# A change to a kernel

A Trainium2 kernel in raw Bass. Each change is traced through the code before it is run; then its result is given, and at the end why.

## The inputs

From the reference program:

~~~python
D_MODEL = 1024
BATCH = 1
SEQ = 512
DEPTH = 1
HEAD_DIM = 64
A_HEADS = 8
A_KV_HEADS = 2
A_WINDOW = 128
B_HEADS = 8
B_KV_GROUPS = 2
CMP_BLOCK = 32
CMP_STRIDE = 16
CMP_HIDDEN = 256
SLC_BLOCK = 64
SLC_TOPK = 16
NSA_WINDOW = 512
NUM_BUCKETS = 32
MAX_DISTANCE = 128
D_FF = 2816
CONV_WIDTH = 3
Q_BLOCK = 128
EPS = 1e-6
NEG = -1e30
BIG = 1e30
A_Q_DIM = A_HEADS * HEAD_DIM
A_KV_DIM = A_KV_HEADS * HEAD_DIM
B_Q_DIM = B_HEADS * HEAD_DIM
B_KV_DIM = B_KV_GROUPS * HEAD_DIM
B_GATE_DIM = 3 * B_HEADS
IN_SPLITS = (A_Q_DIM, A_KV_DIM, A_KV_DIM, B_Q_DIM, B_KV_DIM, B_KV_DIM, B_KV_DIM, B_KV_DIM, B_KV_DIM, B_KV_DIM, B_GATE_DIM, D_MODEL, D_MODEL)
IN_DIM = sum(IN_SPLITS)
IN_OFFSETS = tuple(int(o) for o in np.cumsum(IN_SPLITS)[:-1])
MEM_TOKENS = 256
ROPE_THETA = 10000.0
RMS_EPS = 1e-6
NEG_INF = -1e30
MLA_HEADS = 8
Q_LORA = 256
KV_LORA = 128
MLA_NOPE = 64
MLA_ROPE = 32
MLA_QK = MLA_NOPE + MLA_ROPE
MLA_V = 64
MLA_W = MLA_HEADS * MLA_V
DIFF_HEADS = 4
DIFF_D = 32
def setup_inputs(seed=0):
    out = dict(first_inputs(seed))
    for name, value in second_inputs(seed + 1).items():
        if name != "x":
            out[name + "_2"] = value
    return out
def setup_inputs(seed=0):
    import zlib
    import numpy as np
    out = dict(_drawn_inputs(seed))
    spreads = {}
    factors = {'norm_mix': 8.0,
     'attn_sinks': 8.0,
     'cmp_pos_k': 8.0,
     'norm_ffn': 3.42,
     'conv_b': 6.588,
     'norm_g_2': 8.0,
     'mla_q_norm_g_2': 8.0,
     'mla_kv_norm_g_2': 8.0,
     'mla_qn_g_2': 8.0,
     'mla_kn_g_2': 8.0,
     'diff_qn_g_2': 8.0,
     'diff_kn_g_2': 8.0,
     'diff_lambda_2': 3.683,
     'diff_subln_g_2': 8.0,
     'mem_norm_g_2': 8.0,
     'mem_qn_g_2': 8.0,
     'mem_kn_g_2': 8.0}
    for name, (base, spread) in spreads.items():
        noise = np.random.default_rng([zlib.crc32(name.encode()), seed]).standard_normal(out[name].shape)
        drawn = base * np.exp(spread * noise) if base else spread * noise
        out[name] = __import__('jax').numpy.asarray(drawn.astype(out[name].dtype))
    for name, factor in factors.items():
        out[name] = (out[name] * factor).astype(out[name].dtype)
    return out
~~~

## The kernel

This version passes the check below. Parts that the changes do not touch are left out, as marked.

~~~python
import math
import numpy as np
import concourse.bass as bass
from concourse import mybir
F = mybir.dt.float32
R = mybir.dt.float32r
I32 = mybir.dt.int32
ALU = mybir.AluOpType
ACT = mybir.ActivationFunctionType
AX = mybir.AxisListType
P = 128
SEQ = 512
# ... lines 13 to 23 left out
EPS = 1e-6
# ... lines 25 to 65 left out
class Chain:
    def __init__(self, eng, sem):
        self.eng, self.sem, self.n = eng, sem, 0
    def link(self, ins):
        self.n += 1
        ins.then_inc(self.sem, 1)
        self.eng.wait_ge(self.sem, self.n)
def build(nc, t, out):
    from contextlib import ExitStack
    ctx = ExitStack()
    with ctx:
        def sb(name, shape, dt=F):
            return ctx.enter_context(nc.sbuf_tensor(name, shape, dt))
        def sem(name):
            return ctx.enter_context(nc.semaphore(name))
# ... lines 81 to 84 left out
        with nc.sbuf_tensor("FX", [P, 8, SEQ], F) as FX:
            pass
        FXR = sb("FXR", [P, 8, SEQ], R)
        r_keep = nc.dram_tensor("r_keep", [P, SEQ], F, kind="Internal").ap()
# ... lines 89 to 101 left out
        PB = sb("PB", [P, 7 * SEQ])
# ... lines 103 to 105 left out
        BONE = sb("BONE", [P, P])
# ... lines 107 to 114 left out
        SS = sb("SS", [P, 64])
# ... lines 116 to 119 left out
        PS = ctx.enter_context(nc.psum_tensor("PS", [P, 8, SEQ], F))
# ... lines 121 to 129 left out
        YT, YSQ = PB[:, 5 * SEQ:6 * SEQ], PB[:, 6 * SEQ:7 * SEQ]
        W2 = YT.rearrange("p (w h n) -> p w h n", w=2, h=2)
        def hi(tile):
            return BHI[:, tile, :] if tile < 24 else HHI[:, tile - 24, :] if tile < 32 else XR[:, 2 * (tile - 32), :]
        def lo(tile):
            return BLO[:, tile, :] if tile < 24 else HLO[:, tile - 24, :] if tile < 32 else XR[:, 2 * (tile - 32) + 1, :]
# ... lines 136 to 144 left out
        def col(name, j=0):
            return CL[:, COL[name] + j:COL[name] + j + 1]
# ... lines 147 to 162 left out
        r_fin, r_out, r_in = sem("r_fin"), sem("r_out"), sem("r_in")
# ... lines 164 to 183 left out
        y_out, stored = sem("y_out"), sem("stored")
        stacked = [sem(f"stacked{h}") for h in range(4)]
        paired = [sem(f"paired{h}") for h in range(4)]
        diag = sem("diag")
        x_fin, x_out, x_in, m_tok = sem("x_fin"), sem("x_out"), sem("x_in"), sem("m_tok")
# ... lines 189 to 198 stand in the diff
                        place=CAUSAL["place"] + [(2, 256 + 32 * q_) for q_ in range(4)], groups=[[1, 4, 5, 6, 7], [0, 2], [3]])
        WINDOW = dict(spans=[(0, 128), (0, 256), (128, 256), (256, 256)],
                      place=[(0, 0), (0, 128), (1, 0), (1, 256)], groups=[[0, 1], [2, 3]])
        MEMORY = dict(spans=[(0, 256)] * 4, place=[(0, 0), (0, 256), (1, 0), (1, 256)], groups=[[0, 1], [2, 3]])
# ... lines 203 to 213 left out
        def turned_slot(name, m):
            if name != "ab":
                return GROUP[name][1][m["n"] % 2]
            return PT_AB[m["i"] % 2] if m["i"] else 18
# ... lines 218 to 225 left out
        def halves(m):
            own = m["rows"].start
# ... lines 228 to 232 left out
        ab = []
        heads = [(0, r, g) for r in range(4) for g in range(2)] + [(1, r, g) for r in range(4) for g in range(2)]
        for y, (blk, r, g) in enumerate(heads):
            rows = slice(g * DH, g * DH + DH)
            base = dict(qs=part(g, 4 * blk + r), y=y, rows=rows, ytile=4 * blk + r, bank=6 + y % 2, bias=y, h=4 * g + r, scale=DH ** -0.5)
            if blk == 0:
                ab.append(dict(base, kind="bias", ks=[part(w, K_AT[8][g]) for w in (0, 1)], v=vtok(0, g),
                               nkb=4, kb=window_kb, b0=[128, 0, 0, 0], sink=True, first=True, last=True, **WINDOW))
            else:
                for b, tile in ((1, 9), (2, 10)):
                    ab.append(dict(base, kind="bias", ks=[part(w, K_AT[tile][g]) for w in (0, 1)],
                                   v=vtok(b, g), nkb=4, kb=causal_kb,
                                   b0=[384 - 128 * q_ for q_ in range(4)], gate=12 * g + 3 * r + b,
                                   first=b == 1, last=b == 2, **(WITH_CMP if b == 1 else CAUSAL)))
                ab[-2].update(cmp=12 * g + 3 * r, kcs=[part(w, 22)[:, KC + 32 * g:KC + 32 * g + 32] for w in (0, 1)])
        DQ, DK, DV, MQ, MK, MV, Y_DM, Y_MEM, PT_DM, CQ, CKV = 20, 8, 10, 12, 22, 23, 20, 12, (0, 1280), (16, 15), 14
# ... lines 249 to 251 left out
        dm = []
        for h in range(4):
            for m in range(2):
                dv = whole(DV, 2).rearrange("p (t n) -> p t n", t=NT)
                dm.append(dict(kind="bias", h=h, stack=STACK[h][2 * m:2 * m + 2],
                               v=lambda kb, h=h, dv=dv: dv[:, kb, (h // 2) * P:(h // 2 + 1) * P],
                               nkb=4, kb=causal_kb, b0=[384 - 128 * q_ for q_ in range(4)], scale=32 ** -0.5,
                               y=h, rows=slice(64 * (h % 2), 64 * (h % 2) + 64), ytile=Y_DM + h // 2, ztile=4 + h // 2,
                               bank=6 + h % 2, first=m == 1, last=m == 1, mode=("hold", "sub")[m], diff=True, **CAUSAL))
        for h in range(4):
            rows = slice(64 * (h % 2), 64 * (h % 2) + 64)
            mv = whole(MV).rearrange("p (t n) -> p t n", t=2)
            dm.append(dict(kind="bias", b0=[0, 0, 0, 0], h=h, pair=(lo(24 + h), lo(28 + h)),
                           v=lambda kb, h=h, mv=mv: mv[:, kb, (h // 2) * P:(h // 2 + 1) * P],
                           nkb=2, kb=lambda kb: (0, SEQ), scale=64 ** -0.5, y=4 + h, rows=rows,
                           ytile=Y_MEM + h // 2, ztile=6 + h // 2, bank=6 + h % 2, first=True, last=True, **MEMORY))
        mla = []
        for h in range(NH):
            mla.append(dict(kind="bias", q=[part(w, LQ + h)[0:96] for w in (0, 1)],
                            k=[part(w, LK[h])[0:96] for w in (0, 1)],
                            v=lambda kb, h=h: whole(LV[kb])[:, (h // 2) * P:(h // 2 + 1) * P],
                            nkb=4, kb=causal_kb, b0=[384 - 128 * q_ for q_ in range(4)], scale=96 ** -0.5,
# ... lines 274 to 281 stand in the diff
            for i, m in enumerate(maps):
                m["g0"], m["t0"] = ng, nt
                m["s_free"], m["t_free"] = [], []
                for g, qs in enumerate(m["groups"]):
                    b = m["place"][qs[0]][0]
                    m["s_free"].append(s_bank.get(b))
# ... lines 288 to 293 left out
                m["g1"], m["t1"] = ng, nt
                m["n0"] = m["t0"] if maps is ab else m["t0"] - len([n for n in maps[:i] if "latent" in n or "pair" in n])
                m["i"], m["prev"] = i, maps[i - 1]
                m["slot"] = i % 3 if maps is LATE else (i + 2) % 3 if i >= 9 else i % 2
                m["held"] = [n for n in maps[:i] if n["slot"] == m["slot"]][-1:]
                m["prev2"] = max([n["t1"] for n in maps[:i] if n["slot"] == m["slot"]], default=0)
# ... lines 300 to 306 stand in the diff
                    m["p"].append(at)
                    at += nk
        for m in LATE:
            m["pack"] = True
        GROUP = {"ab": (ab, PT_AB), "late": (LATE, PT_DM)}
        def diff_tile(maps, i):
            if 0 <= i < len(maps) and maps[i].get("diff") and maps[i]["last"] and maps[i]["h"] % 2:
                return maps[i]["h"] // 2
# ... lines 315 to 321 stand in the diff
            if m["slot"] == 2:
                return X[:, 4:8, :].rearrange("p a b -> p (a b)")[:, 0:1280]
# ... lines 324 to 351 left out
        def late(g, tiles, kpart, bank, tb):
# ... lines 353 to 364 left out
        SQUARES_OF = [n for n, h in enumerate(HEADS) if not h["mla"]]
# ... lines 366 to 400 left out
        def turned_block(m, pt, kb):
            q0, q1 = m["kb"](kb)
            if "pack" not in m:
                return BF[:, pt + kb, :]
            at = pt + packed(m, kb, q0 // P)
            return PACK[:, at:at + q1 - q0]
# ... lines 407 to 419 left out
        def _(sp):
# ... lines 421 to 424 left out
            sp.dma_start(RW[:, :], bass.AP(t["rows"].tensor, 0, [[0, P], [1, NROW]])).then_inc(ld_small, 16)
# ... lines 426 to 469 left out
            def stack_heads():
                sp.wait_ge(unit_used, UNIT["wout2"] - 1)
                for h in range(1, 4):
                    if h == 3:
                        sp.wait_ge(unit_used, UNIT["wout2"])
                        sp.wait_ge(ATT["late"]["scores"], mla[2]["g1"])
                    for m in range(2):
                        stack_part(h, m)
            def pair_heads():
                sp.wait_ge(h_lo, 8)
                sp.wait_ge(ATT["late"]["scores"], dm[3]["g1"])
                for h in range(4):
                    rows = slice(64 * (h % 2), 64 * (h % 2) + 64)
                    for w in range(2):
                        sp.dma_start(lo(24 + h)[64 * w:64 * w + 64, :].bitcast(F), part(w, MQ + h // 2)[rows, :].bitcast(F)).then_inc(paired[h], 16)
                sp.wait_ge(ATT["late"]["scores"], dm[5]["g1"])
# ... lines 486 to 506 left out
        def _(pool):
# ... lines 508 to 517 left out
            pool.memset(BONE[0:64, 0:64], 1.0).then_inc(consts, 1)
            pool.wait_ge(consts, 3)
            pool.memset(BONE[64:128, 64:128], 1.0).then_inc(consts, 1)
# ... lines 521 to 534 left out
            def widest(m):
                pool.wait_ge(ATT["late"]["normed"], m["n0"] + 1)
# ... lines 537 to 557 left out
                if h % 2:
                    low_halves(at, at + 1)
                    at += 1
# ... lines 561 to 566 stand in the diff
                    if m["i"] < 2:
                        low_halves(UNIT["wout2"] + m["i"], UNIT["wout2"] + m["i"] + 1)
                elif m.get("mode") == "hold":
# ... lines 570 to 574 left out
                elif "pair" in m:
                    pool.wait_ge(ATT["late"]["normed"], m["n0"] + 1)
                    for q in m["groups"][1]:
# ... lines 578 to 583 stand in the diff
            chain = Chain(act, act_step)
            def stream(c, n=0, i=0):
                if isinstance(c, int) and n == 0 and c >= NPOS:
# ... lines 587 to 590 left out
                act.activation(WHI[:, c % 2, :], RAW[:, c % 2, :], ACT.Copy).then_inc(split_hi, 1)
            def used(c, n=0, i=0):
                act.wait_ge(unit_used, (c + 1) + n * i)
            def norm_tile(k, i, s, done=None):
# ... lines 595 to 601 left out
                act.activation(tile_at(HHI, i, s), x, ACT.Copy, scale=gain_at(NORM_GAIN[k], i, s)).then_inc(n_hi, 1)
                for m in range(per):
                    act.activation(SQ[(n + m) % 2], x, ACT.Square, scale=gain_at("g_final", i, s) if m else 1.0).then_inc(n_sq, 1)
# ... lines 605 to 614 left out
            for kt in range(KT):
                if kt % 2 == 0:
                    act.wait_ge(ld_x[kt // 2], 16)
                act.activation(HHI[:, kt, :], X[:, kt, :], ACT.Copy, scale=col("g_mix", kt)).then_inc(n_hi, 1)
            stream(1)
            for kt in range(KT):
# ... lines 621 to 629 left out
                act.activation(SQ[kt % 2], X[:, kt, :], ACT.Square).then_inc(n_sq, 1)
# ... lines 631 to 638 left out
            for c in range(13):
                if c != 1:
                    stream(u + (c + 3 if c else 4))
                if c < 11:
                    act.wait_ge(scaled, c + 1)
                    ps = PS[:, c % 4, :]
                    if c < 8:
                        act.activation(hi(c)[0:64, :], ps[0:64, :], ACT.Copy)
                        act.activation(lo(c)[64:128, :], ps[64:128, :], ACT.Copy).then_inc(proj_hi, 1)
# ... lines 648 to 670 left out
            for tk in range(NT):
                act.activation(V_TOK[:, tk, :], PS[:, 4 + tk, 0:384], ACT.Copy, scale=RT[:, tk:tk + 1]).then_inc(v_hi, 1)
# ... lines 673 to 682 left out
            act.activation(FX[0:64, 6, :], PS[64:128, 2, :], ACT.Copy).then_inc(cmp_half, 1)
            act.wait_ge(cmp_sum, 1)
            act.activation(FX[0:64, 6, :], FX[0:64, 7, :], ACT.Gelu_apprx_tanh).then_inc(gelu_done, 1)
            def attention(name):
# ... lines 687 to 700 stand in the diff
                        pt = turned_slot(name, m)
                        for g, qs in enumerate(m["groups"]):
                            act.wait_ge(A["turned"], m["t0"] + g + 1)
                            for q in [q for q in qs if q <= 4]:
                                for to, src in turned_aps(m, pt, q):
                                    ins = act.activation(to, src, ACT.Copy)
                            ins.then_inc(A["p_hi"], 1)
                    if name == "ab" and i == 1:
                        act.wait_ge(gelu_t, 1)
                        act.activation(FX[:, 7, 0:256], PS[:, 2, 0:256], ACT.Copy).then_inc(gelu_copied, 1)
# ... lines 711 to 717 left out
                    if name == "ab" and i == LATE_K:
                        act.wait_ge(A["scores"], ab[8]["g0"])
# ... lines 720 to 723 left out
                    if i + 1 < len(maps):
                        m = maps[i + 1]
                        for g, qs in enumerate(m["groups"]):
                            act.wait_ge(A["biased"], m["g0"] + g + 1)
# ... lines 728 to 738 left out
                        if name == "late" and i == 0:
                            stream(UNIT["wout2"])
                            tanh_gate(5)
                            for tk in range(NT):
# ... lines 743 to 746 left out
                                act.activation(whole(LV[tk]), PS[:, (4, 5, 6, 7)[tk], :], ACT.Copy).then_inc(vm_hi, 1)
                        if name == "late" and i == 1:
                            stream(UNIT["wout2"] + 1)
                        if name == "late" and i == mla[6]["i"]:
                            act.wait_ge(A["scores"], maps[i]["g0"])
                            act.dma_start(X[:, 0:4, :], x_keep[:, 0:4, :]).then_inc(x_in, 16)
# ... lines 753 to 759 stand in the diff
                            act.wait_ge(A["biased"], m["g0"])
                            bias_load(m["bias"] + 1)
                    if name == "ab" and 0 <= i - 2 < len(maps) and maps[i - 2]["last"]:
                        m = maps[i - 2]
                        rows, yt = m["rows"], hi(m["ytile"])
                        act.wait_ge(A["pv"], m["n"])
                        for half, qs in halves(m):
                            ins = act.activation(blocks_of(yt[rows, :], qs), blocks_of(PS[half:half + DH, m["bank"], :], qs), ACT.Copy)
                        ins.then_inc(A["y_hi"], 1)
                    if name == "ab":
                        for u in fills(i - 1):
                            stream(ga_unit(u) + 2)
                    if name == "ab" and UA_FILL.get(i - 1, 0) % 2:
                        stream(UNIT["ua"] + UA_FILL[i - 1] // 2 + 2)
                    if name == "ab" and 0 <= i - 7 < 2 * NH and i % 2:
                        gate_a((i - 7) // 2)
# ... lines 776 to 795 stand in the diff
                s = j % 2
                for e in range(2):
# ... lines 798 to 805 left out
                for e in range(2):
                    act.wait_ge(merge_dve, 6 * j + 3 + e)
                    act.activation(hi(14 + 2 * j + e), FX[:, 4 + 2 * e + s, :], ACT.Copy).then_inc(merge_act, 1)
# ... lines 809 to 812 left out
            def tanh_gate(z):
# ... lines 814 to 816 left out
                act.activation(YT, FX[:, z, :], ACT.Tanh).then_inc(z_tanh, 1)
# ... lines 818 to 828 left out
            def ffn(i):
                for s in range(2):
# ... lines 831 to 846 left out
                    act.activation(dst, FX[:, 6 + s, :], ACT.Copy).then_inc(ffn_act, 1)
# ... lines 848 to 865 left out
            def square_free(k):
                at = SQUARES_OF.index(k)
                if at:
                    last = SQUARES_OF[at - 1]
                    act.wait_ge(h_nrm if HEADS[last]["rope"] else h_rin, last + 1)
            def head_square(k):
# ... lines 872 to 876 left out
                act.activation(scratch(k)[0][:, 0:n], tok[:, 0:n], ACT.Square).then_inc(h_sq, 1)
                if "v" in h:
# ... lines 879 to 881 left out
                    act.activation(v, src, ACT.Copy).then_inc(h_v, 1)
            def head_root(k):
                act.wait_ge(h_rin, k + 1)
                n = 16 if HEADS[k]["mla"] else 64
                act.activation(SS[:, 0:n], SS[:, 0:n], ACT.Sqrt).then_inc(h_rs, 1)
# ... lines 887 to 1023 left out
        def _(dve):
            chain = Chain(dve, dve_step)
# ... lines 1026 to 1072 left out
            def low_from_psum(dst_lo, dst_hi, src):
                return dve.tensor_tensor(dst_lo, src, dst_hi.bitcast(F), ALU.subtract)
            for c in range(11):
# ... lines 1076 to 1080 left out
                ps = PS[:, c % 4, :]
# ... lines 1082 to 1116 left out
            dve.tensor_tensor(FX[0:64, 7, :], PS[0:64, 2, :], FX[0:64, 6, :], ALU.add).then_inc(cmp_sum, 1)
            def biased(A, m):
# ... lines 1119 to 1123 left out
                if m["prev2"]:
                    dve.wait_ge(A["turned"], m["prev2"])
# ... lines 1126 to 1130 left out
                for g, qs in enumerate(m["groups"]):
# ... lines 1132 to 1144 left out
                    ins.then_inc(A["biased"], 1)
            def normed(A, m):
# ... lines 1147 to 1152 left out
                if m.get("mode") == "hold":
                    dve.reciprocal(stat(m, WT), stat(m, SUM)).then_inc(first_sums, 1)
# ... lines 1155 to 1184 left out
            def attention(name):
                maps, pts = GROUP[name]
                A = ATT[name]
                for i in range(-1, len(maps) + 3):
# ... lines 1189 to 1203 left out
                    if name == "ab" and i == 2:
                        dve.wait_ge(cmp_hi, 1)
                        for g in range(2):
                            rows, kc = slice(64 * g, 64 * g + 64), slice(KC + 32 * g, KC + 32 * g + 32)
                            for half in (slice(0, 64), slice(64, 128)):
                                low_from_psum(lo(22)[half, kc], hi(22)[rows, kc], PS[rows, 2, 32 * g:32 * g + 32])
# ... lines 1210 to 1228 stand in the diff
                        dve.wait_ge(A["y_hi"], m["y"] + 1)
                        for half, qs in halves(m):
                            ins = low_from_psum(blocks_of(yl[rows, :], qs), blocks_of(yh[rows, :], qs),
                                                blocks_of(PS[half:half + DH, m["bank"], :], qs))
                        ins.then_inc(A["y_lo"], 1)
# ... lines 1234 to 1245 left out
                    if name == "ab" and i - 1 in UA_FILL:
# ... lines 1247 to 1251 left out
                        dve.wait_ge(ga_sig, n + 1)
                        dve.scalar_tensor_tensor(out=X[:, n, :], in0=X[:, n, :], scalar=1.0, in1=PS[:, ua_bank(n), :],
                                                 op0=ALU.add, op1=ALU.mult).then_inc(ua_done, 1)
# ... lines 1255 to 1276 stand in the diff
                ang = COS[:, :, 0:16]
                link(dve.tensor_tensor(ang, KR[:, :, 0:1].broadcast_to([P, NT, 16]),
                                       row("inv", 16)[:, None, :].broadcast_to([P, NT, 16]), ALU.mult))
                magic = 1.5 * 2.0 ** 23
                c1, c2, c3 = 6.28125, float(np.float32(2 * math.pi - 6.28125)), 0.0
                c3 = 2 * math.pi - c1 - c2
                for n, dst, shift in ((1, COS, 0.25), (2, SIN, 0.0)):
# ... lines 1284 to 1291 left out
                    if n == 2:
                        dve.memset(SS[:, :], 1.0).then_inc(ang_ready, 1)
            for j in range(4):
# ... lines 1295 to 1310 left out
                for e in range(2):
                    dve.wait_ge(merge_dve, 6 * j + 1 + e)
                    dve.scalar_tensor_tensor(out=FX[:, 4 + 2 * e + s, :], in0=X[:, 2 * j + e, :], scalar=0.5,
                                             in1=FX[:, 4 + 2 * e + s, :], op0=ALU.mult, op1=ALU.add).then_inc(merge_dve, 1)
                for e in range(2):
                    dve.wait_ge(merge_act, 4 * j + 3 + e)
                    n = 14 + 2 * j + e
                    low_from_psum(lo(n), hi(n), FX[:, 4 + 2 * e + s, :]).then_inc(merge_dve, 1)
            def residual(name, per, done, k=None):
                def one(i):
                    for s in range(2):
                        dve.wait_ge(unit_used, UNIT[name] + 2 * per * i + per * (s + 1))
                        x = tile_at(X, i, s)
                        dve.tensor_tensor(x, PS[:, s, :], x, ALU.add).then_inc(done, 1)
# ... lines 1325 to 1336 left out
            def ffn(i):
                for s in range(2):
# ... lines 1339 to 1342 left out
                    for tap in (1, 0):
                        for e in range(2):
# ... lines 1345 to 1352 left out
                            dve.scalar_tensor_tensor(out=y, in0=PS[:, 2 * e + s, 0:SEQ - sh], scalar=cv[:, tap:tap + 1],
                                                     in1=y, op0=ALU.mult, op1=ALU.add).then_inc(ffn_dve, 1)
# ... lines 1355 to 1361 left out
                    low_from_psum(l_, h_, FX[:, 6 + s, :]).then_inc(ffn_dve, 1)
# ... lines 1363 to 1372 left out
            def down_add(i, s):
# ... lines 1374 to 1376 left out
                dve.tensor_tensor(x, PS[:, s, :], x, ALU.add).then_inc(x2_done, 1)
# ... lines 1378 to 1380 left out
            def head_norm(k):
# ... lines 1382 to 1385 left out
                dve.wait_ge(h_sq, 1 + len([n for n in HEADS[:k] if not n["mla"]]))
# ... lines 1387 to 1606 left out
        def _(pe):
# ... lines 1608 to 1738 left out
            def turn(A, m):
                pr = prob(m)
                for g, qs in enumerate(m["groups"]):
                    if "pair" in m and g == 1:
                        pe.wait_ge(mem_half, m["h"] + 1)
                    elif "latent" in m and g == 2:
                        pe.wait_ge(wide_last, 1 + len([n for n in LATE[:m["i"]] if "latent" in n]))
                    else:
                        pe.wait_ge(A["normed"], m["n0"] + g + 1)
                    if m["t_free"][g]:
                        pe.wait_ge(A["p_hi"], m["t_free"][g])
                    elif "bias" in m:
                        pe.wait_ge(ga_done, 1 if m.get("sink") else 8)
                    for q in qs:
                        if q >= 4:
                            if q == 4:
                                ins = pe.transpose(PS[:, 5, 256:384], prob_cmp(m), IDN[:, :])
                            continue
                        (b, o), (k0, nk) = m["place"][q], m["spans"][q]
                        for j in range(nk // P):
# ... lines 1759 to 1797 stand in the diff
                            ins = pe.matmul(blocks_of(PS[half:half + DH, m["bank"], :], seen), m["v"](kb),
                                            blocks_of(turned_block(m, pt, kb), seen), start=m["first"] and kb == 0,
                                            stop=m["last"] and kb == m["nkb"] - 1, skip_group_check=True)
                if "cmp" in m:
                    own = m["rows"].start
# ... lines 1803 to 1806 left out
                ins.then_inc(A["pv"], 1)
            def attention(name):
                maps, pts = GROUP[name]
                A = ATT[name]
                for i in range(0 if name == "late" else -2, len(maps) + 2):
                    if name == "late" and i == 0:
                        scores(A, maps[2])
                        pe.wait_ge(scaled, SCALED["z"] + 8)
# ... lines 1815 to 1833 stand in the diff
                        turn(A, maps[i])
                    if name == "ab":
                        up_a(A, i)
                    if name == "ab":
                        for u in FILL.get(i, []):
                            gate_a(u)
                    if name == "ab" and i in (0, 1):
                        compressed(i)
                    if diff_tile(maps, i - 3) is not None:
# ... lines 1843 to 1853 stand in the diff
                    if name == "ab" and i == len(maps):
                        gate_b(0, 1)
            def gate_b(j, e):
                unit_T(UNIT["merge"] + 3 * j + e, 4 * (j % 2) + e, H).then_inc(unit_used, 1)
            def up_a(A, i):
                if i in UA_FILL:
                    n = UA_FILL[i]
                    c = UNIT["ua"] + n // 2
                    if n == 7:
                        pe.wait_ge(A["biased"], ab[-1]["g1"])
                    else:
                        pe.wait_ge(A["y_lo"], 8 + n)
# ... lines 1866 to 1873 left out
            for j in range(4):
# ... lines 1875 to 1879 left out
                else:
                    pe.wait_ge(ATT["ab"]["y_lo"], 16)
# ... lines 1882 to 1885 left out
            def dense(name, acts, done, order, tile_ready):
                c0 = UNIT[name]
                unit_T(c0, 0, acts, subs=order, tile_ready=tile_ready).then_inc(unit_used, 1)
                unit_T(c0 + 1, 1, acts).then_inc(unit_used, 1)
                with pe.Fori(1, 4) as i:
                    for s in range(2):
                        pe.wait_ge(done, 2 * i + (s - 1))
                        unit_T(c0 + s, s, acts, 2, i).then_inc(unit_used, 1)
# ... lines 1894 to 1896 left out
            def ffn(i):
                for s in range(2):
                    if not isinstance(i, int):
                        pe.wait_ge(ffn_dve, 12 * i + (6 * s - 12 + 4))
                    for e in range(2):
                        first = isinstance(i, int) and s == 0 and e == 0
                        unit_T(u + 2 * s + e, 2 * e + s, H, 4, i, norm=1 if first else None).then_inc(unit_used, 1)
# ... lines 1904 to 2027 left out
            scores(A, LATE[0])
            pe.wait_ge(scaled, SCALED["z"] + 7)
            unit_T(tail("z5"), 3, H, subs=range(0, 4), last=False)
            scores(A, LATE[1])
            unit_T(tail("z5"), 3, H, subs=range(4, 8), first=False).then_inc(unit_used, 1)
# ... lines 2033 to 2045 stand in the diff
    d = np.maximum(dist, 1).astype(np.float32)
    large = 16 + (np.log(d / np.float32(16)) / np.float32(math.log(8.0)) * np.float32(16)).astype(np.int32)
# ... lines 2048 to 2110 left out
    rows = np.concatenate([a["mla_qn_g_2"][0], a["mla_kn_g_2"][0], a["diff_qn_g_2"][0], a["diff_kn_g_2"][0],
                           a["mem_qn_g_2"][0], a["mem_kn_g_2"][0], a["attn_sinks"][0], inv,
                           a["diff_lambda_2"][0].reshape(-1)])[None]
# ... lines 2114 to 2128 left out
~~~

## The check

Each version is built for the chip and then run in the instruction-level simulator with its race detector on. The run must end, and the outputs must be finite and agree with the reference within bounds. A version can fail by a data race, a semaphore race, a deadlock, NaN or inf, wrong values, a read of memory that it has not written, or a refusal by the build. The simulator fills memory that was never written with NaN and refuses most reads of bytes that still belong to an earlier tile.

## Change 1, to the kernel above

~~~diff
--- before.py
+++ after.py
@@ -189,10 +189,11 @@
         ATT = {g: {s: sem(f"{g}_{s}") for s in
                    ("scores", "biased", "exped", "normed", "turned", "p_hi", "p_lo", "pv", "y_f", "y_hi", "y_lo")}
                for g in ("ab", "late")}
+        dm_root, pool_step = sem("dm_root"), sem("pool_step")
         dm_sq, dm_tot, dm_rin, dm_rstd, dm_spread, dm_read, dm_y, dm_hi, dm_lo, k_mm = [sem(s) for s in
             ("dm_sq", "dm_tot", "dm_rin", "dm_rstd", "dm_spread", "dm_read", "dm_y", "dm_hi", "dm_lo", "k_mm")]
-        LATE_ORDER = [("mla", 0), ("mla", 1), ("diff", 0), ("mla", 2), ("mla", 3), ("diff", 1), ("mla", 4), ("diff", 2),
-                      ("mla", 5), ("diff", 3), ("mla", 6), ("mem", 0), ("mem", 1), ("mem", 2), ("mem", 3), ("mla", 7)]
+        LATE_ORDER = [("mla", 0), ("mla", 1), ("mla", 2), ("mla", 3), ("diff", 0), ("diff", 1), ("mla", 4), ("mla", 5),
+                      ("diff", 2), ("diff", 3), ("mla", 6), ("mla", 7), ("mem", 0), ("mem", 1), ("mem", 2), ("mem", 3)]
         CAUSAL = dict(spans=[(0, 128), (0, 256), (0, 384), (0, 512)], place=[(0, 0), (2, 0), (0, 128), (1, 0)],
                       groups=[[1], [0, 2], [3]])
         WITH_CMP = dict(spans=CAUSAL["spans"] + [(0, 32)] * 4,
@@ -274,8 +275,10 @@
                             y=h, rows=slice(64 * (h % 2), 64 * (h % 2) + 64), ytile=LQ + h // 2, ztile=h // 2,
                             bank=6 + h % 2, first=True, last=True, latent=True, **CAUSAL))
         LATE = [m for n, h in LATE_ORDER for m in (dm[2 * h:2 * h + 2] if n == "diff" else dm[8 + h:9 + h] if n == "mem" else [mla[h]])]
-        for n, m in enumerate([m for m in LATE if m["last"]]):
-            m["y"], m["bank"] = n, 6 + n % 2
+        turned = [m for m in LATE if m["last"]]
+        for n, m in enumerate(turned):
+            m["y"], m["bank"], m["end"], m["mate"] = n // 2, 6 + n // 2 % 2, n % 2 == 1, turned[n - 1]
+        ENDS = turned[1::2]
         for maps in (ab, LATE):
             n = ng = nt = 0
             s_bank, t_bank = {}, {}
@@ -300,7 +303,7 @@
                 if m.get("mode") != "hold":
                     n += 1
                 m["n"] = n
-                if maps is LATE and not m.get("diff"):
+                if maps is LATE and m.get("end") and not m.get("diff"):
                     m["yf"] = 1 + len([n for n in maps[:i] if "yf" in n])
                 at, m["p"] = 0, []
                 for k0, nk in m["spans"]:
@@ -315,7 +318,8 @@
             return None
         LAST_THIRD = max(m["i"] for m in LATE if m["slot"] == 2)
         DIFF_AT = [m["i"] for m in LATE if m.get("diff") and m["last"] and m["h"] % 2]
-        DIFF_BANK = [LATE[DIFF_AT[0]]["bank"], 5]
+        SUM_BANK = [LATE[j]["bank"] for j in DIFF_AT]
+        SPREAD_BANK = [SUM_BANK[0], 5]
         def prob(m):
             if m["slot"] == 2 and "latent" not in m and "diff" not in m and "pair" not in m:
                 return FX[:, 5:8, :].rearrange("p a b -> p (a b)")[:, 0:1280]
@@ -561,6 +565,18 @@
             low_halves(at, UNIT["mem"])
             pool.wait_ge(split_lo, UNIT["down2"] + 1)
             low_halves(UNIT["down2"] + 1, UNIT["wout2"])
+            chain = Chain(pool, pool_step)
+            def newton(tile):
+                x, y, t = SS[:, 0:8], SS[:, 8:16], SS[:, 16:24]
+                pool.wait_ge(dm_rin, tile + 1)
+                for n in range(3):
+                    chain.link(pool.tensor_tensor(t, y, y, ALU.mult))
+                    chain.link(pool.tensor_tensor(t, t, x, ALU.mult))
+                    chain.link(pool.tensor_scalar(t, t, -0.5, 1.5, ALU.mult, ALU.add))
+                    ins = pool.tensor_tensor(y, y, t, ALU.mult)
+                    if n < 2:
+                        chain.link(ins)
+                ins.then_inc(dm_root, 1)
             for m in LATE:
                 if "latent" in m:
                     widest(m)
@@ -578,6 +594,8 @@
                         ap = prob_of(m, q)
                         ins = pool.tensor_scalar(ap, ap, stat(m, WT)[:, q:q + 1], None, ALU.mult)
                     ins.then_inc(mem_half, 1)
+                if diff_tile(LATE, m["i"] - 3) is not None:
+                    newton(diff_tile(LATE, m["i"] - 3))
             low_halves(UNIT["wout2"] + 2, NPOS)
         @block.scalar
         def _(act):
@@ -687,14 +705,16 @@
                 maps, pts = GROUP[name]
                 A = ATT[name]
                 for i in range(-1, len(maps) + (3 if name == "late" else 2)):
-                    tile = diff_tile(maps, i - 4)
+                    tile = diff_tile(maps, i - 5)
                     if tile is not None:
-                        act.wait_ge(dm_rin, tile + 1)
-                        act.activation(YSQ.rearrange("p (g e) -> p g e", g=8), SS[:, 0:8, None].broadcast_to([P, 8, 64]),
-                                       ACT.Sqrt).then_inc(dm_rstd, 1)
+                        act.wait_ge(dm_root, tile + 1)
+                        act.activation(YSQ.rearrange("p (g e) -> p g e", g=8), SS[:, 8:16, None].broadcast_to([P, 8, 64]),
+                                       ACT.Copy).then_inc(dm_rstd, 1)
                     if 0 <= i - 1 < len(maps) and maps[i - 1].get("mode") != "hold":
                         m = maps[i - 1]
-                        if m["n"] > 2:
+                        if name == "late" and m["y"]:
+                            act.wait_ge(A["pv"], m["y"])
+                        if name == "ab" and m["n"] > 2:
                             act.wait_ge(A["pv"], m["n"] - 2)
                         if name == "ab" and i - 1 == 1:
                             act.wait_ge(A["pv"], 1)
@@ -753,7 +773,7 @@
                         if name == "late" and i == LAST_THIRD + 1:
                             act.wait_ge(A["turned"], maps[LAST_THIRD]["t1"])
                             act.dma_start(X[:, 4:8, :], x_keep[:, 4:8, :]).then_inc(x_in, 16)
-                        if name == "late" and i == DIFF_AT[1] + 5:
+                        if name == "late" and i == DIFF_AT[1] + 6:
                             act.wait_ge(dm_lo, 2)
                             act.dma_start(YT, r_keep).then_inc(r_in, 16)
                         if "bias" in m and m["last"] and m["bias"] + 1 < 16 and m["bias"] >= 1:
@@ -776,20 +796,17 @@
                     if tile is not None:
                         act.wait_ge(dm_y, tile + 1)
                         act.activation(hi(Y_DM + tile), YT, ACT.Copy).then_inc(dm_hi, 1)
-                    if name == "late" and 0 <= i - 2 < len(maps) and maps[i - 2]["last"]:
+                    if name == "late" and 0 <= i - 2 < len(maps) and maps[i - 2].get("end"):
                         m = maps[i - 2]
-                        rows, yt = m["rows"], hi(m["ytile"])
-                        act.wait_ge(A["pv"], m["n"])
                         if m.get("diff"):
-                            if m["h"] == 2:
+                            act.wait_ge(A["pv"], m["y"] + 1)
+                            if m["h"] == 3:
                                 act.wait_ge(dm_lo, 1)
-                            act.activation(YT[rows, :], PS[rows, m["bank"], :], ACT.Copy).then_inc(A["y_hi"], 1)
-                            if m["h"] % 2:
-                                act.wait_ge(A["y_hi"], m["y"] + 1)
-                                act.activation(YSQ, YT, ACT.Square).then_inc(dm_sq, 1)
+                            act.activation(YT, PS[:, m["bank"], :], ACT.Copy).then_inc(A["y_hi"], 1)
+                            act.activation(YSQ, PS[:, m["bank"], :], ACT.Square).then_inc(dm_sq, 1)
                         else:
                             act.wait_ge(A["y_f"], m["yf"])
-                            act.activation(yt[rows, :], PS[rows, m["bank"], :], ACT.Copy).then_inc(A["y_hi"], 1)
+                            act.activation(hi(m["ytile"]), PS[:, m["bank"], :], ACT.Copy).then_inc(A["y_hi"], 1)
             attention("ab")
             u = UNIT["merge"]
             for j in range(4):
@@ -1210,19 +1227,18 @@
                         for q in range(NT):
                             ins = dve.tensor_copy(v_cmp(q)[32 * q:32 * q + 32, :], PS[0:32, 2, P:2 * P])
                         ins.then_inc(cmp_lo, 1)
-                    tile = diff_tile(maps, i - 4)
+                    tile = diff_tile(maps, i - 5)
                     if tile is not None:
                         dve.wait_ge(dm_spread, tile + 1)
-                        dve.scalar_tensor_tensor(out=YT, in0=YT, scalar=col("subln"), in1=PS[:, DIFF_BANK[tile], :],
+                        dve.scalar_tensor_tensor(out=YT, in0=YT, scalar=col("subln"), in1=PS[:, SPREAD_BANK[tile], :],
                                                  op0=ALU.mult, op1=ALU.mult).then_inc(dm_read, 1)
                         dve.wait_ge(dm_read, tile + 1)
                         dve.scalar_tensor_tensor(out=YT, in0=YT, scalar=1.0 - LAM_INIT, in1=FX[:, 4 + tile, :],
                                                  op0=ALU.mult, op1=ALU.mult).then_inc(dm_y, 1)
                     if 0 <= i - 3 < len(maps) and "yf" in maps[i - 3]:
                         m = maps[i - 3]
-                        rows = m["rows"]
                         dve.wait_ge(A["y_hi"], m["y"] + 1)
-                        low_from_psum(lo(m["ytile"])[rows, :], hi(m["ytile"])[rows, :], PS[rows, m["bank"], :]).then_inc(A["y_lo"], 1)
+                        low_from_psum(lo(m["ytile"]), hi(m["ytile"]), PS[:, m["bank"], :]).then_inc(A["y_lo"], 1)
                     if name == "ab" and 0 <= i - 3 < len(maps) and maps[i - 3]["last"]:
                         m = maps[i - 3]
                         rows, yh, yl = m["rows"], hi(m["ytile"]), lo(m["ytile"])
@@ -1255,22 +1271,17 @@
                     if tile is not None:
                         dve.wait_ge(dm_hi, tile + 1)
                         low_from_psum(lo(Y_DM + tile), hi(Y_DM + tile), YT).then_inc(dm_lo, 1)
-                    if name == "late" and 0 <= i - 2 < len(maps) and maps[i - 2]["last"]:
+                    if name == "late" and 0 <= i - 2 < len(maps) and "yf" in maps[i - 2]:
                         m = maps[i - 2]
-                        rows = m["rows"]
-                        ps = PS[rows, m["bank"], :]
-                        if not m.get("diff"):
-                            dve.wait_ge(A["pv"], m["n"])
-                            away = 64 - rows.start
-                            dve.tensor_tensor(ps[:, 0:256], PS[away:away + 64, m["bank"], 0:256], FX[rows, m["ztile"], 0:256],
-                                              ALU.mult)
-                            dve.tensor_tensor(ps[:, 256:512], ps[:, 256:512], FX[rows, m["ztile"], 256:512],
-                                              ALU.mult).then_inc(A["y_f"], 1)
+                        dve.wait_ge(A["pv"], m["y"] + 1)
+                        ps = PS[:, m["bank"], :]
+                        dve.tensor_tensor(ps, ps, FX[:, m["ztile"], :], ALU.mult).then_inc(A["y_f"], 1)
                     if diff_tile(maps, i - 3) is not None:
                         tile = diff_tile(maps, i - 3)
                         dve.wait_ge(dm_tot, tile + 1)
-                        link(dve.tensor_scalar(SS[:, 0:8], PS[:, DIFF_BANK[tile], 0:8], 1.0 / 64, EPS, ALU.mult, ALU.add))
-                        dve.reciprocal(SS[:, 0:8], SS[:, 0:8]).then_inc(dm_rin, 1)
+                        link(dve.tensor_scalar(SS[:, 0:8], PS[:, SUM_BANK[tile], 0:8], 1.0 / 64, EPS, ALU.mult, ALU.add))
+                        dve.tensor_scalar(SS[:, 8:16].bitcast(I32), SS[:, 0:8].bitcast(I32), -0.5, float(0x5F3759DF),
+                                          ALU.mult, ALU.add).then_inc(dm_rin, 1)
             attention("ab")
             def rope_angles():
                 link(dve.tensor_copy(KR[:, :, 0], POS[:, :]))
@@ -1759,39 +1770,35 @@
                             p0 = m["p"][q] + j * P
                             ins = pe.transpose(PS[:, 3 + b, o + j * P:o + (j + 1) * P], pr[:, p0:p0 + P], IDN[:, :])
                     ins.then_inc(A["turned"], 1)
+            def values_of_two(A, m):
+                pe.wait_ge(A["p_hi"], m["t1"])
+                y = m["y"]
+                if y >= 2:
+                    before = ENDS[y - 2]
+                    if "yf" in before:
+                        pe.wait_ge(A["y_lo"], before["yf"])
+                    elif before["h"] == 1:
+                        pe.wait_ge(dm_read, 1)
+                    else:
+                        pe.wait_ge(dm_rin, 2)
+                for kb in range(m["nkb"]):
+                    q0, q1 = m["kb"](kb)
+                    for one in (m["mate"], m):
+                        own = one["rows"].start
+                        ins = pe.matmul(PS[own:own + 64, m["bank"], q0:q1], one["v"](kb)[:, own:own + 64],
+                                        turned_block(one, turned_slot("late", one), kb), start=kb == 0, stop=kb == m["nkb"] - 1,
+                                        skip_group_check=True)
+                ins.then_inc(A["pv"], 1)
             def values(name, A, m, pts):
                 pe.wait_ge(A["p_hi"], m["t1"])
                 y = m["y"]
                 if m["first"] and y >= 2:
-                    if name == "ab":
-                        pe.wait_ge(A["y_lo"], y - 1)
-                    else:
-                        before = [n for n in LATE if n["last"]][y - 2]
-                        if not before.get("diff"):
-                            pe.wait_ge(A["y_lo"], before["yf"])
-                        elif before["h"] % 2 and m["bank"] == DIFF_BANK[before["h"] // 2]:
-                            pe.wait_ge(dm_read, before["h"] // 2 + 1)
-                        else:
-                            pe.wait_ge(A["y_hi"], y - 1)
+                    pe.wait_ge(A["y_lo"], y - 1)
                 if m["first"] and name == "ab" and y > 8:
                     pe.wait_ge(ua_done, y - 8)
                 pt = turned_slot(name, m)
                 for kb in range(m["nkb"]):
                     q0, q1 = m["kb"](kb)
-                    if name == "late" and not m.get("diff"):
-                        own = m["rows"].start
-                        v = m["v"](kb)[:, own:own + 64]
-                        p = turned_block(m, pt, kb)
-                        for half, c0, c1 in ((own, max(q0, 256), q1), (64 - own, q0, 256)):
-                            if c0 < c1:
-                                ins = pe.matmul(PS[half:half + 64, m["bank"], c0:c1], v, p[:, c0 - q0:c1 - q0],
-                                                start=kb == 0, stop=kb == m["nkb"] - 1 or c1 <= 256 and kb == 1,
-                                                skip_group_check=True)
-                        continue
-                    if name == "late":
-                        ins = pe.matmul(PS[:, m["bank"], q0:q1], m["v"](kb), turned_block(m, pt, kb), start=m["first"] and kb == 0,
-                                        stop=m["last"] and kb == m["nkb"] - 1, skip_group_check=True)
-                        continue
                     for half, qs in halves(m):
                         seen = [q for q in qs if q0 <= q * P < q1]
                         if seen:
@@ -1815,19 +1822,19 @@
                         pe.wait_ge(vm_hi, 2)
                     if name == "late" and i == 1:
                         pe.wait_ge(vm_hi, 4)
-                    if name == "late" and i == DIFF_AT[1] + 5:
-                        pe.wait_ge(dm_read, 2)
                     if name == "ab" and i + 2 == 8:
                         pe.wait_ge(cmp_lo, 1)
                     if 0 <= i + 2 < len(maps) and (name, i) != ("late", 0):
                         scores(A, maps[i + 2])
                     if name == "ab":
                         filler(A, i)
-                    if diff_tile(maps, i - 4) is not None:
-                        tile = diff_tile(maps, i - 4)
+                    if diff_tile(maps, i - 5) is not None:
+                        tile = diff_tile(maps, i - 5)
                         pe.wait_ge(dm_rstd, tile + 1)
+                        if tile == 1:
+                            pe.wait_ge(A["p_hi"], mla[7]["t1"])
                         for tk in range(NT):
-                            ins = pe.matmul(PS[:, DIFF_BANK[tile], tk * P:(tk + 1) * P], YSQ[:, tk * P:(tk + 1) * P],
+                            ins = pe.matmul(PS[:, SPREAD_BANK[tile], tk * P:(tk + 1) * P], YSQ[:, tk * P:(tk + 1) * P],
                                             IDN[:, :], start=True, stop=True, skip_group_check=True)
                         ins.then_inc(dm_spread, 1)
                     if 0 <= i < len(maps) and maps[i].get("mode") != "hold":
@@ -1843,11 +1850,13 @@
                         tile = diff_tile(maps, i - 3)
                         pe.wait_ge(dm_sq, tile + 1)
                         for tk in range(NT):
-                            ins = pe.matmul(PS[:, DIFF_BANK[tile], 2 * tk:2 * tk + 2], YSQ[:, tk * P:(tk + 1) * P], BONE[:, 0:P:64],
+                            ins = pe.matmul(PS[:, SUM_BANK[tile], 2 * tk:2 * tk + 2], YSQ[:, tk * P:(tk + 1) * P], BONE[:, 0:P:64],
                                             start=True, stop=True, skip_group_check=True)
                         ins.then_inc(dm_tot, 1)
-                    if 0 <= i - 1 < len(maps) and maps[i - 1].get("mode") != "hold":
+                    if name == "ab" and 0 <= i - 1 < len(maps):
                         values(name, A, maps[i - 1], pts)
+                    if name == "late" and 0 <= i - 1 < len(maps) and maps[i - 1].get("end"):
+                        values_of_two(A, maps[i - 1])
                     if name == "ab":
                         for u in TAIL.get(i, []):
                             gate_a(u)
@@ -2033,13 +2042,12 @@
             pe.wait_ge(h_lo, 8)
             value_part()
             attention("late")
-            pe.wait_ge(dm_lo, 2)
+            pe.wait_ge(A["biased"], LATE[-1]["g1"])
             YO = [Y_DM, Y_DM + 1, Y_MEM, Y_MEM + 1]
             yo = lambda j: (hi(LQ + j), lo(LQ + j)) if j < 4 else (hi(YO[j - 4]), lo(YO[j - 4]))
-            dense("wout2", yo, y_out, [4, 5, 6, 7, 0, 1, 2, 3],
-                  {4: (A["biased"], LATE[-1]["g1"]), 6: (A["y_lo"], max(dm[8]["yf"], dm[9]["yf"])),
-                   7: (A["y_lo"], max(dm[10]["yf"], dm[11]["yf"])), 0: (A["y_lo"], max(m["yf"] for m in mla[:4])),
-                   2: (A["y_lo"], mla[5]["yf"]), 3: (A["y_lo"], mla[7]["yf"])})
+            dense("wout2", yo, y_out, range(8),
+                  {0: (A["y_lo"], mla[3]["yf"]), 2: (A["y_lo"], mla[5]["yf"]), 3: (A["y_lo"], mla[7]["yf"]), 4: (dm_lo, 2),
+                   6: (A["y_lo"], dm[9]["yf"]), 7: (A["y_lo"], dm[11]["yf"])})
     return nc
 def _t5_bucket(dist):
     dist = np.maximum(dist, 0)
~~~

### Trace

1. Hunks in order.
 - New semaphores `dm_root` and `pool_step`; new `LATE_ORDER`.
 - `m["y"]`, `bank`, `end`, `mate` and `ENDS` are set per pair of turned maps; `yf` goes only to non-diff ends.
 - `DIFF_BANK` splits into `SUM_BANK` and `SPREAD_BANK`.
 - Pool gains `newton` on SS[:, 0:24].
 - ACT: root tile at i-5, copied from SS[:, 8:16]; a new `pv` wait; whole-tile y copies; the r_in reload moves one later.
 - DVE: spread at i-5, whole-tile low parts and gate product, an integer seed into SS[:, 8:16].
 - PE: `values_of_two`, a smaller `values`, spread at i-5, `wait_ge(dm_read, 2)` removed, new wout2 order.

2. New order by index: mla0-3 at 0-3, d0 at 4,5, d1 at 6,7, mla4,5 at 8,9, d2 at 10,11, d3 at 12,13, mla6,7 at 14,15, mem0-3 at 16-19. `ENDS`: mla1, mla3, d1, mla5, d3, mla7, mem1, mem3, y 0-7, banks 6,7,6,7,6,7,6,7. yf is 1 to 4 for mla1,3,5,7, then 5 and 6 for mem1 and mem3. `DIFF_AT` = [7, 13], `SUM_BANK` = [6, 6], `SPREAD_BANK` = [6, 5]. `end` is set before the loop that reads it. A hold map keeps its old `y`, but each printed late reader excludes hold maps or selects ends.

3. Matmuls: `PS[own:own + 64, m["bank"], q0:q1]` with `start=kb == 0`. Two accumulation groups are open in one bank. Does the second start clear the first? The mate owns partitions 0-63, the end owns 64-127. The Trainium skill's PSUM page says the cleared zero region is the bank times the quadrants written, so groups in different quadrants are independent. Block 0 of a causal map reaches every query block, so its start covers all 512 columns; memory maps use (0, SEQ). Each pair shares `h // 2`, so v's 64-column slice lands on its own rows.

4. Turned slots: n%2 alternates between two PACK slots, and a pair fills both. ACT for the next pair waits `act.wait_ge(A["pv"], m["y"])`. Map 2 has y=1, so it waits for pv 1, issued by PE at i=2; ACT copies map 2 at its i=3. Does that stall PE? PE at i=2 needs p_hi of map 1 (ACT i=2) and the earlier turn, none behind the wait. Middle: map 5 (y=2) is copied at ACT i=6 and needs pv 2 from PE i=4. Last: map 18 (y=7) is copied at i=19 and needs pv 7 from PE i=18. No cycle. The mate and the end are both covered by `pe.wait_ge(A["p_hi"], m["t1"])`.

5. Reuse of banks 6 and 7. y=2 waits y_lo 1, y=3 waits y_lo 2. y=4 (PE i=14) follows d1 and waits dm_read 1, from DVE i=12. y=5 waits y_lo 3. y=6 (PE i=18) follows d3 and waits dm_rin 2, from DVE i=16, which reads the sums last in bank 6 since that tile spreads in bank 5. y=7 waits y_lo 4. y_hi rises once per end and DVE asks for `m["y"] + 1`, which agrees.

6. Bank 5 for tile 1: could a turn still be read there? Turned blocks use 3+b; CAUSAL has b=2, MEMORY has b 0 and 1. mla7 (15) is the last causal map, and `pe.wait_ge(A["p_hi"], mla[7]["t1"])` precedes the spread at i=18. Maps 18 and 19 turn into banks 3 and 4, so the removed dm_read wait guarded a reuse that is gone. `dense` writes banks 0 and 1, after `A["biased"]` for the last map.

7. The chain for tile 0. ACT i=9 waits pv 3 (PE i=8), copies YT, squares PSUM into YSQ, dm_sq. PE i=10 sums, dm_tot. DVE i=10 forms x, links, seeds, dm_rin. Pool after map 10 runs newton, dm_root. ACT i=12 writes YSQ; PE i=12 spreads; DVE i=12 reads. Does Pool block anything DVE i=10 needs? Pool handles map 10's hold work before newton, and maps 8 and 9 earlier. For tile 1, Pool issues mem0's `mem_half` before newton at map 16, so PE's turn of 16 and the sum at PE i=16 do not wait on newton. ACT i=18 then waits dm_root 2, and turn(17) at PE i=17 needs mem_half 2 only after newton, which by then has its dm_rin. No cycle among printed waits.

8. Hazards on shared scratch. The YT copy carries y_hi but DVE reads YT after dm_spread: dm_spread follows dm_rstd, a later ACT instruction, and the skill calls ACT strict FIFO. Tile 1's YT and YSQ writes at ACT i=15 wait dm_lo 1 under `if m["h"] == 3`, which follows dm_spread 1. The reload into YT at i=19 waits dm_lo 2. SS[:, 0:24] for tile 1: DVE has waited dm_spread 1, which follows dm_rstd 1 (ACT's read of 8:16) and dm_root 1 (Pool's reads). Pool's t is written before it is read, and each dependent step goes through `chain.link`.

9. Seed arithmetic: x is positive, at least 1e-6, so its bits as int32 are positive and below 2^31; `-0.5*bits + 0x5F3759DF` stays positive. DVE converts integers to fp32, so the result is coarse by about 64 to 128 units, a relative error far below the seed's own. Three Newton steps `y*(1.5 - 0.5*x*y*y)` take a 3.5 % seed error to fp32 level. Pool operands are all SBUF. The result is 1/sqrt(x), which equals the old sqrt of the reciprocal, so Copy replaces Sqrt correctly.

10. The gate product `tensor_tensor(ps, ps, FX[:, m["ztile"], :])` has one PSUM input and fp32 output, legal. ztile and ytile depend on h//2, so both heads of a pair share them. Whole-tile writes to LQ+j occur after scores of the query held there: LQ+0 at ACT i=3, LQ+1 at i=5, LQ+3 at i=17.

11. Moves in order against DMAs: `stack_heads` waits mla[2]'s g1, reached at PE i=0. `pair_heads` waits dm[3] (index 7) with mla0-3 scored, as before. The X[:, 0:4] load at index 14 sees the same set scored before it. Slot 2 ends at index 17, and the load at i=18 waits its turn. The placement of STACK, LK and the scores function's waits is left out.

12. Wout2 tiles 0,1 wait y_lo 2, tile 2 waits 3, tile 3 waits 4, tiles 4,5 wait dm_lo 2, tile 6 waits 5, tile 7 waits 6. Every named map has a yf. DVE runs to i=22, so mem3's low part is issued there. Two more semaphores join a total that cannot be formed here.

13. Weighing: no fault met. The riskiest new access is the spread into bank 5 without a following guard, closed by `pe.wait_ge(A["p_hi"], mla[7]["t1"])` and mem's banks 3 and 4; next, the reuse of bank 6 at y=6, closed by `pe.wait_ge(dm_rin, 2)`. The remaining risk lies in unseen tile placements under the new order. The forecast is a pass.

Verdict before the run: it passes the check (chance of passing: 79 in 100).

### Result

The version deadlocked.

~~~text
DeadlockException: Deadlock detected!
simulate(): machine quiescent with 8 timeline(s) still parked — deadlock:
  The program has branches, so an instruction said to be still to come may never run.
  Core 0: DVE is stuck at I-4215 (TensorScalarPtr, kernel.py:1606): r_in (Sem150) is 0 and must be >= 16. Nothing found on this core adds to it.
  Core 0: PE is stuck at I-8656 (RegisterAlu, just before kernel.py:1620): y_out (Sem197) is 0 and must be >= 1. DVE I-4218 (TensorTensor, kernel.py:1614) would add 1, but comes 2 instructions after I-4215, where DVE is stuck; 7 more instructions would add to it.
  Core 0: SP is stuck at I-367 (DMACopy, kernel.py:502): split_lo (Sem120) is 150 and must be >= 151. PL I-601 (TensorTensor, kernel.py:529) adds 1 on each pass of its loop, and PL is stuck in that loop at I-601; 1 more instruction would add to it.
  Core 0: PL is stuck at I-601 (TensorTensor, kernel.py:529): split_hi (Sem119) is 150 and must be >= 151. ACT I-2297 (Activation, kernel.py:609) adds 1 on each pass of its loop, and ACT is stuck in that loop at I-2297; 1 more instruction would add to it.
  Core 0: ACT is stuck at I-2297 (Activation, kernel.py:609): unit_used (Sem121) is 148 and must be >= 149. PE I-8681 (Matmult, kernel.py:1622) would add 1, but comes 24 instructions after I-8656, where PE is stuck; 1 more instruction would add to it.
~~~

## Trying a fix

DVE waits for `r_in` at 16, and nothing found on the core adds to it. The only printed increment is ACT's reload `act.dma_start(YT, r_keep)`, nested under `if i + 1 < len(maps):`. LATE holds 20 maps, so that body ends at i=18. `DIFF_AT[1]` is 13, and the changed condition `i == DIFF_AT[1] + 6` asks for 19, so the DMA is never emitted. PE, ACT, Pool and SP stand behind DVE: y_out 0, unit_used 148, split_hi 150, split_lo 150. Going back to + 5 would wait for `dm_lo` 2 at i=18, before ACT itself gives `dm_hi` 2 there. The repair can issue the reload at i=19, outside the guard, after that increment. The other printed late loads, at 14 and 18, remain inside it.

~~~diff
--- before.py
+++ after.py
@@ -774,7 +774,4 @@
                             act.wait_ge(A["turned"], maps[LAST_THIRD]["t1"])
                             act.dma_start(X[:, 4:8, :], x_keep[:, 4:8, :]).then_inc(x_in, 16)
-                        if name == "late" and i == DIFF_AT[1] + 6:
-                            act.wait_ge(dm_lo, 2)
-                            act.dma_start(YT, r_keep).then_inc(r_in, 16)
                         if "bias" in m and m["last"] and m["bias"] + 1 < 16 and m["bias"] >= 1:
                             act.wait_ge(A["biased"], m["g0"])
@@ -797,4 +794,7 @@
                         act.wait_ge(dm_y, tile + 1)
                         act.activation(hi(Y_DM + tile), YT, ACT.Copy).then_inc(dm_hi, 1)
+                    if name == "late" and i == DIFF_AT[1] + 6:
+                        act.wait_ge(dm_lo, 2)
+                        act.dma_start(YT, r_keep).then_inc(r_in, 16)
                     if name == "late" and 0 <= i - 2 < len(maps) and maps[i - 2].get("end"):
                         m = maps[i - 2]
~~~

ACT's late loop runs to i=22, so the reload is emitted at i=19. Its wait needs DVE's i=18 low part, which follows ACT's i=18 `dm_hi`, so no cycle forms. The last readers of YT precede `dm_lo` 2, and no later map is a diff end. The message shows every engine past the late attention. What remains is a fault hidden behind the stop, such as wrong values from the integer seed or a tile placement in left-out lines. Chance of passing: 86 in 100.

The patched version passed the check.

The pass confirms that the missing reload was the fault and that no second one hid behind it for the check; the patched version was not run on a chip. The patch cures: it adds one DMA the program lacked, gives up no part of the change, and leaves no printed place to mend. The forecast's "every engine past the late attention" rests partly on left-out lines. No run tested the other hunks alone.

## Why change 1 failed

The rule is that a wait needs an instruction in the built program that raises its semaphore. The Python conditions decide what is built, so a trip number counts only together with each guard around it. The rule comes from the code, confirmed by the message.

Before the change the trigger was 13 + 5 = 18, the last trip the guard lets through; that protected the reload. A chip would hang too (not run): the printed code holds no other instruction that raises `r_in`.

The trace in hindsight. Step 8 went wrong: "The reload into YT at i=19 waits dm_lo 2." It computed the right trip and assumed that the trip issues the load. It checked the wait in front of the DMA and never asked whether the enclosing block is entered. Step 2 had already counted the indices 0 to 19, which is all that the guard's test needs. Step 1's "the r_in reload moves one later" is true of the condition only: in the built program the reload is gone.

Step 7's "No cycle among printed waits" holds, but this deadlock needs no cycle: one wait simply has no producer. Step 13 therefore ranked the wrong access as riskiest.

The neighbouring load at `LAST_THIRD + 1` falls at 18 and is emitted, as step 11 says.

To carry over. When a change shifts a trip number such as `i == DIFF_AT[1] + 6`, or reorders the list that it is derived from, evaluate every enclosing guard at the trip that the condition names. If the block is never entered, find which semaphore loses its only increment.
